# A change to a kernel

A Trainium2 kernel in raw Bass. Each change is traced through the code before it is run; then its result is given, and at the end why.

## The inputs

From the reference program:

~~~python
D_MODEL = 1024
BATCH = 1
SEQ = 512
DEPTH = 1
RET_HEADS = 8
RET_DK = 64
RET_DV = 128
RET_CHUNK = 128
DIFF_HEADS = 8
DIFF_DK = 64
DIFF_DV = 2 * DIFF_DK
Q_BLOCK = 128
EPS = 1e-6
RET_QK = RET_HEADS * RET_DK
RET_V = RET_HEADS * RET_DV
DIFF_QK = DIFF_HEADS * 2 * DIFF_DK
DIFF_V = DIFF_HEADS * DIFF_DV
IN_SPLITS = (RET_QK, RET_QK, RET_V, RET_V, DIFF_QK, DIFF_QK, DIFF_V, DIFF_V, D_MODEL, D_MODEL)
N_IN = 2 * RET_QK + 2 * RET_V + 2 * DIFF_QK + 2 * DIFF_V + 2 * D_MODEL
D_MIX = D_MODEL
A_HEAD_DIM = 64
A_HEADS = (D_MIX // 2) // A_HEAD_DIM
A_WIDTH = A_HEADS * A_HEAD_DIM
DILATED_PATTERNS = ((128, 1), (512, 4), (2048, 16))
BLOCK = 128
B_HEADS = 8
QK_NOPE_DIM = 64
QK_ROPE_DIM = 32
V_HEAD_DIM = (D_MIX - A_WIDTH) // B_HEADS
B_WIDTH = B_HEADS * V_HEAD_DIM
Q_LORA_RANK = 256
KV_LORA_RANK = 128
ROPE_THETA = 10000.0
REL_BUCKETS = 32
REL_MAX_DISTANCE = 2048
IN_COLS = sum(IN_SPLITS_2)
_drawn_inputs = setup_inputs
def setup_inputs(seed=0):
    out = dict(first_inputs(seed))
    for name, value in second_inputs(seed + 1).items():
        if name != "x":
            out[name + "_2"] = value
    return out
def setup_inputs(seed=0):
    import zlib
    import numpy as np
    out = dict(_drawn_inputs(seed))
    spreads = {}
    factors = {'norm_g': 3.206,
     'ret_norm_g': 8.0,
     'diff_q_norm_g': 8.0,
     'diff_k_norm_g': 8.0,
     'diff_lq1': 200.0,
     'diff_lk1': 53.648,
     'diff_lq2': 8.0,
     'diff_lk2': 8.0,
     'diff_sub_norm_g': 8.0,
     'rel_bias_2': 8.0,
     'norm_gain_2': 6.105,
     'a_q_gain_2': 8.0,
     'a_k_gain_2': 8.0,
     'q_c_gain_2': 8.0,
     'kv_c_gain_2': 8.0,
     'qn_gain_2': 8.0,
     'qr_gain_2': 8.0,
     'kn_gain_2': 8.0,
     'kr_gain_2': 8.0}
    for name, (base, spread) in spreads.items():
        noise = np.random.default_rng([zlib.crc32(name.encode()), seed]).standard_normal(out[name].shape)
        drawn = base * np.exp(spread * noise) if base else spread * noise
        out[name] = __import__('jax').numpy.asarray(drawn.astype(out[name].dtype))
    for name, factor in factors.items():
        out[name] = (out[name] * factor).astype(out[name].dtype)
    return out
~~~

## The kernel

This version passes the check below. Parts that the changes do not touch are left out, as marked.

~~~python
from contextlib import ExitStack
import numpy as np
import concourse.bass as bass
from concourse import mybir
F32 = mybir.dt.float32
F32R = mybir.dt.float32r
I32 = mybir.dt.int32
ALU = mybir.AluOpType
ACT = mybir.ActivationFunctionType
AX = mybir.AxisListType
P = 128
S = 512
D = 1024
TT = S // P
KD = D // P
EPS = 1e-6
MASKED = -1.0e30
RH, RDK, RDV = 8, 64, 128
H, DK, DV = 8, 64, 128
N_IN = 9216
A_W = 512
QL, KVL, ROPE, NOPE = 256, 128, 32, 64
IN2 = 4 * A_W + QL + KVL + ROPE + A_W
LAM_INIT = 0.8 - 0.6
MLA_K = NOPE + ROPE
RAW_SLOTS, CHUNK = 2, 2
SPLIT_SLOTS = 4
NCOL = 44
TOP = 3.0e38
Z_CQ, Z_KCAT, Z_QLAT = 1536, 1536, 2304
RSQRT_MAGIC = 1597463007.0
ROUND_MAGIC = 1.5 * 2.0 ** 23
TWO_PI_PARTS = (6.28125, 0.00193023681640625, 5.0663948059082e-06, 9.8371e-10)
def plan():
    g = []
    g += [("w_in", 512 * i, 512, KD, "copy", 512 * i) for i in range(4)]
    g += [("w_in", 7168 + 512 * i, 512, KD, "tanh", 512 * i) for i in range(2)]
    g += [("w_in", 2048 + 512 * i, 512, KD, "gate", 512 * i) for i in range(2)]
    g += [("ret_w_o", 512 * i, 512, KD, "mix", 512 * i) for i in range(2)]
    for i in range(2):
        g += [("w_in", 3072 + 1024 * j + 512 * i, 512, KD, "copy", 1024 * j + 512 * i) for j in range(3)]
        g += [("w_in", 6144 + 512 * i, 512, KD, "gate_d", 512 * i)]
    g += [("w_in", 8192 + 512 * i, 512, KD, "tanh", 512 * i) for i in range(2)]
    g += [("diff_w_o", 512 * i, 512, KD, "mixadd", 512 * i) for i in range(2)]
    g += [("w_out", 512 * i, 512, KD, "residual", 512 * i) for i in range(2)]
    g += [("w_in_2", 2048, 416, KD, "copy", Z_CQ)]
    g += [("w_in_2", 512 * i, 512, KD, "copy", 512 * i) for i in range(2)]
    g += [("w_uq_2", 384 * i, 384, QL // P, "copy", Z_QLAT + 384 * i) for i in range(2)]
    g += [("w_ukv_2", 512 * i, 512, KVL // P, "copykv", 512 * i) for i in range(2)]
    g += [("w_in_2", 1024, 512, KD, "copy", 1024)]
    g += [("w_in_2", 1536, 512, KD, "gateT", 0), ("w_in_2", 2464, 512, KD, "gateT", 512)]
    g += [("w_out_2", 512 * i, 512, KD, "residual", 512 * i) for i in range(2)]
    return g
GROUPS = plan()
NG = len(GROUPS)
NK = [g[3] for g in GROUPS]
SLAB0 = [sum(NK[:i]) for i in range(NG)]
GROUP_OF = [g for g in range(NG) for _ in range(NK[g])]
CHUNKS = [(g, k, min(CHUNK, NK[g] - k)) for g in range(NG) for k in range(0, NK[g], CHUNK)]
CHUNK_OF = [c for c, (_, _, n) in enumerate(CHUNKS) for _ in range(n)]
CHUNK_START = [SLAB0[g] + k for g, k, _ in CHUNKS]
BY_ACT = [g[4] in ("copy", "copykv", "tanh") for g in GROUPS]
G_RET_OUT, G_DIFF_OUT, G_OUT, G_LAYER2, G_UQ, G_UKV, G_OUT2 = 8, 20, 22, 24, 27, 29, 34
G_ROW, G_LAM, G_RET0, G_RET, G_LAT, G_CT, G_KHEADS, G_QHEADS, G_ATT2 = 1, 2, 3, 4, 24, 25, 30, 31, 33
G_QD, G_DIFF, G_DIFF0, G_DIFF1 = 10, 13, 13, 19
HEAD_NORM = {10: 0, 11: 1024, 14: 512, 15: 1536, 25: 0, 26: 512}
TURNED = {0: ("x", "h", 0), G_RET_OUT: ("o", "o", 8), G_DIFF_OUT: ("o", "o", 16), G_OUT: ("m", "h", 41),
          G_LAYER2: ("x", "h", 24)}
TURN0 = {g: KD * i for i, g in enumerate(TURNED)}
EARLY = (G_RET_OUT, G_DIFF_OUT, G_OUT)
DIFF_FIRST, DIFF_SECOND, DIFF_THIRD, DIFF_LAST = 10, 116, 160, 208
def diff_due(v):
# ... lines 73 to 82 stand in the diff
        return 0
    return min(ATT_STEPS, -(-ATT_STEPS * (v + 1 - ATT_WAIT) // (ATT_SLOTS - ATT_WAIT)))
def att_jobs():
    jobs = [("q", 0, 0), ("q", 0, 1), ("s", 0)]
    for n in range(ATT_STEPS):
        if n + 1 < 64:
            jobs.append(("s", n + 1))
        if 0 <= n - 3 < 64:
            jobs.append(("t", n - 3))
        if turned_at(n) is not None:
            jobs.append(("q", *turned_at(n)))
    return jobs
def turned_at(n):
    h = (n + 6) // 4
    if n % 4 not in (0, 2) or h >= 16 or (h < 8 and h % 2):
        return None
    return (h // 2 if h < 8 else h - 4, int(n % 4 == 0))
def in_diff(g):
    return G_DIFF0 <= g <= G_DIFF1
def in_att(g):
    return G_ATT2 <= g <= G_OUT2
def in_steps(g):
    return in_diff(g) or in_att(g)
def normed_in(g):
    return in_diff(g) and g - 1 in HEAD_NORM and g - 1 > G_DIFF
NORMED_INPUT = [g[0] in ("w_in", "w_in_2") for g in GROUPS]
def shape_constants():
    f = np.float32
    lg = np.log1p(-np.exp2(f(-5.0) - np.arange(RH, dtype=f))).astype(f)
    pos = np.arange(P, dtype=f)
    rel = pos[None, :] - pos[:, None]
    decay_t = np.where(rel[None] >= 0, np.exp(np.maximum(rel, 0)[None] * lg[:, None, None]), 0).astype(f)
    k_decay = np.exp((P - 1.0 - pos)[:, None] * lg[None]).astype(f)
    q_decay = np.exp((pos + 1.0)[:, None] * lg[None]).astype(f)
    chunk = np.exp(P * lg).astype(f)
    chunk_cols = np.stack([np.repeat(chunk[2 * p:2 * p + 2], RDK) for p in range(RH // 2)], 1)
    dist = (pos[:, None] + (S - P) - np.arange(S, dtype=f)[None]).astype(f)
    alibi = np.where(dist >= 0, -dist, f(MASKED) * 256).astype(f)
    causal = np.where(dist >= 0, 0, f(MASKED)).astype(f)
    d = np.arange(640) - (P - 1)
    dd = np.maximum(d, 0)
    large = 16 + (np.log(np.maximum(dd, 1).astype(f) / f(16)) / f(np.log(128.0)) * f(16)).astype(np.int32)
    bucket = np.where(dd < 16, dd, np.minimum(large, 31))
    count = sum(((dd % r == 0) & (dd // r <= w // r)).astype(int) for w, r in ((128, 1), (512, 4), (2048, 16)))
    valid = (d >= 0) & (count > 0)
    onehot = ((bucket[None] == np.arange(32)[:, None]) & valid[None]).astype(f)
    logc = np.where(valid, np.log(np.maximum(count, 1)), MASKED).astype(f)
    inv_freq = (10000.0 ** (-np.arange(0, ROPE, 2, dtype=np.float64) / ROPE)).astype(f)
    small = np.concatenate([k_decay, q_decay, chunk_cols, np.tile(inv_freq[None], (P, 1))], 1).astype(f)
    return {
        "c_ident": np.eye(P, dtype=f),
        "c_decay": np.ascontiguousarray(decay_t.transpose(1, 0, 2)).reshape(P, RH * P),
        "c_small": np.ascontiguousarray(small),
        "c_alibi": alibi, "c_causal": causal, "c_onehot": onehot,
        "c_logc": np.tile(logc[None], (H, 1)).astype(f),
    }
def build(nc, a):
    with ExitStack() as ctx:
        def sb(name, shape, dt, scope=ctx):
            return scope.enter_context(nc.sbuf_tensor(name, shape, dt))
        def sem(name):
            return ctx.enter_context(nc.semaphore(name))
# ... lines 145 to 380 left out
        def _(act):
# ... lines 382 to 427 left out
                                       scale=rms[:, 0, 1, t:t + 1]).then_inc(th_ready, 1)
                    count["th"] += 1
            def turned(dst, gain):
                act.wait_ge(t_ready, count["t"] + 1)
                act.activation(dst, A[count["t"] % 4][:, :], ACT.Copy, scale=gain).then_inc(t_hi, 1)
                count["t"] += 1
            def row_squares(layer):
                for t in range(TT):
                    if layer:
                        act.wait_ge(z_by_dve, dve_evacs[G_LAYER2])
                        act.wait_ge(t_lo, 32)
                    c = 4 * layer + t
                    act.activation(o_sb[:, t, :], x_sb[:, t, :], ACT.Square,
                                   accum_out=acc[:, c:c + 1]).then_inc(acc_ready, 1)
            def retention(stage):
                def turned_q(p):
                    act.wait_ge(r_t, turn_job("q", p) + 1)
                    for hh in range(2):
                        rows = slice(RDK * hh, RDK * (hh + 1))
                        last = act.copy(ret_queries(p)[rows, hh, :], A[2][rows, :])
                    last.then_inc(r_turned, 1)
                def turned_k(p):
                    act.wait_ge(r_t, turn_job("k", p) + 1)
                    act.activation(rk[:, p % 2, :], A[2][:, :], ACT.Copy, scale=RDK ** -0.5).then_inc(r_turned, 1)
                pairs = RH // 2
                if stage == 1:
                    act.wait_ge(q_zeros, 2)
                    turned_q(0)
                if stage == 2:
                    turned_k(0)
                if stage == 3:
                    turned_k(1)
                if stage == 5:
                    turned_q(1)
                for p in range(1, pairs + 1) if stage == KD else ():
                    if p + 1 < pairs:
                        turned_k(p + 1)
                    for hh in range(2):
                        h = 2 * (p - 1) + hh
                        act.wait_ge(r_i, 2 * p)
                        act.copy(o_sb[:, :, RDV * h:RDV * (h + 1)],
                                 Z[hh][:, :].rearrange("p (t e) -> p t e", t=TT)).then_inc(r_xe, 1)
                        if hh == 0 and p + 1 < pairs:
                            turned_q(p + 1)
            def diff_queries(w):
                act.wait_ge(qk_t, 2 * w + 1)
                act.activation(qT_hi[:, w % 2, :], diff_qk_bank(w, 0)[:, :], ACT.Copy,
                               scale=gains(DIFF, w)[0]).then_inc(qk_hi, 1)
            def diff_keys(w):
                act.wait_ge(qk_t, 2 * w + 2)
                act.activation(kT_hi[:, w % 2, :], diff_qk_bank(w, 1)[:, :], ACT.Copy,
                               scale=gains(DIFF, w)[1]).then_inc(qk_hi, 1)
            def diff():
                N = 4 * H
                for n in range(N + 4):
                    h, i = divmod(n, 4)
                    if n < N:
                        for j in range(2):
                            act.wait_ge(s_max, 2 * n + j + 1)
                            p = prob_at(DIFF, j, n, P * (i + 1))
                            act.activation(p, p, ACT.Exp, bias=nmax[:, j, n:n + 1], scale=-1.0,
                                           accum_out=rsum[:, n, j:j + 1]).then_inc(s_exp, 1)
# ... lines 490 to 496 stand in the diff
                        for t in range(TT):
                            c = 32 + H * t + hd
                            act.activation(prob[:, 1, 0, P * t:P * (t + 1)], A[3][:, DV * t:DV * (t + 1)], ACT.Square,
                                           accum_out=stat[:, c:c + 1]).then_inc(o_squared, 1)
                    yield
            def att_qk(w, i):
                job, K = ATT2["j0"] + w, rows_of(ATT2, w)
                src, gain = bank2["q", w, i], gains(ATT2, w)[i]
                act.wait_ge(qk_t, 2 * job + i + 1)
                if i == 0 and w < H // 2:
                    for hh in range(2):
                        rows = slice(DK * hh, DK * (hh + 1))
                        last = act.activation(pair_queries(w)[0][rows, hh, :], src[rows, :], ACT.Copy, scale=gain[rows, :])
                    last.then_inc(qk_hi, 1)
                    return
                act.activation((qT_hi, kT_hi)[i][0:K, w % 2, :], src[0:K, :], ACT.Copy, scale=gain).then_inc(qk_hi, 1)
            def split_pair(p):
                act.wait_ge(head_gated, p + 1)
                slab_freed(act, SLAB0[G_ATT2] + p)
                act.copy(hT_hi[:, p, :], gateT[:, p, :]).then_inc(pair_hi, 1)
            def attention():
                ph, N = ATT2, 8 * H
                for n in range(ATT_STEPS):
                    h, i = divmod(n, 4)
                    if 0 <= n - 4 < N and n % 2 == 0:
                        m = n - 4
                        wm = P * (m % 4 + 1)
                        act.wait_ge(p_t, ph["n0"] + m + 1)
                        if m >= 4:
                            act.wait_ge(o_mm, ph["n0"] + m - 3)
                        act.copy(pT[:, m % 4, 0:wm], bank2["t", m][:, 0:wm]).then_inc(p_by_act, 1)
                    if n < N:
                        p0 = prob_at(ph, 0, n, P * (i + 1))
                        act.wait_ge(s_max, set_count(ph, n) + 1)
                        act.activation(p0, p0, ACT.Exp, bias=nmax[:, 0, n % 32:n % 32 + 1], scale=-1.0,
                                       accum_out=rsum[:, n % 32, 0:1]).then_inc(s_exp, 1)
                        if i == 3 and h + 2 < H:
                            act.dma_start(bias[:, h % 2, :], dilated_bias(h + 2)).then_inc(dil_in[h % 2], 16)
                    if n and turned_at(n - 1):
                        att_qk(*turned_at(n - 1))
                    if n >= 14 and n % 8 == 6:
                        split_pair((n - 14) // 8)
                    yield
            def att_slot(g, k, steps):
                v = TT * (KD * (g - G_ATT2) + k)
                for t in range(TT):
                    if t == 1:
                        hi(SLAB0[g] + k + 3)
                    if 31 <= v + t < 35:
                        take(G_ATT2, v + t - 31)
                    for _ in range(att_due(v + t) - att_due(v + t - 1)):
                        next(steps)
            def diff_slot(g, k, steps):
                s, v = SLAB0[g] + k, TT * (KD * (g - G_DIFF0) + k)
                hi(s + 3)
                if g == G_DIFF0 and k == 1:
                    diff_queries(0)
                    diff_keys(0)
                if g + 1 in EARLY and k >= 4:
                    turned(turn_dst[TURNED[g + 1][1]][0][:, k - 4, :], turn_gain(g + 1, k - 4))
                for t in range(TT):
# ... lines 558 to 633 left out
        def _(pool):
# ... lines 635 to 667 left out
                    pool.wait_ge(z_by_act, 16)
                    decayed_keys(0)
                if stage == 3:
                    decayed_keys(1)
                for p in range(1, RH // 2 + 1) if stage == KD else ():
                    if p + 1 < RH // 2:
                        decayed_keys(p + 1)
                    for hh in range(2):
                        h = 2 * (p - 1) + hh
                        pool.wait_ge(r_o, h + 1)
                        square(o_sb[:, :, RDV * h:RDV * (h + 1)], 512)
            def query_square(i):
                t, half = divmod(i, 2)
                square(z_sb[:, t, Z_QLAT + 384 * half:Z_QLAT + 384 * (half + 1)], 384, squares2)
            def head_square(g, t):
                c0 = HEAD_NORM[g]
                pool.wait_ge(z_by_act, act_evacs[g] + t + 1)
                square(z_sb[:, t, c0:c0 + 512], 512, squares2)
            def key_square(t):
                pool.wait_ge(z_by_act, act_evacs[G_KHEADS + 1])
                square(m_sb[:, t, :].rearrange("p (h e) -> p h e", h=H)[:, :, 0:NOPE], 512, squares2)
            def latent_queries(step):
                if step == 0:
                    pool.wait_ge(latent, 3)
                rope = q4[:, :, :, NOPE:MLA_K]
                half = ROPE // 2
                t1, t2 = rope[:, :, :, 0:half], rope[:, :, :, half:ROPE]
                spare = m_sb[:, :, :].rearrange("p t (h e) -> p t h e", h=H)
                a1, a2 = spare[:, :, :, 0:half], spare[:, :, :, half:ROPE]
                sin = sin_k.unsqueeze(2).broadcast_to([P, TT, H, half])
                cos = cos_k.unsqueeze(2).broadcast_to([P, TT, H, half])
                t = step % TT
                if step < 3 * TT:
                    if step < TT:
                        q, f = q4[:, t, :, 0:NOPE], rstd[:, 8 * t:8 * t + 8].unsqueeze(2).broadcast_to([P, H, NOPE])
                    elif step < 2 * TT:
                        q, f = rope[:, t, :, :], rstd[:, 32 + 8 * t:40 + 8 * t].unsqueeze(2).broadcast_to([P, H, ROPE])
                    else:
                        q, f = rope[:, t, :, :], rope_g[:, 0, :].unsqueeze(1).broadcast_to([P, H, ROPE])
                    link(pool.tensor_tensor(q, q, f, ALU.mult))
                    return
                out, x, y, op = ((a1, t1, sin, ALU.mult), (a2, t2, sin, ALU.mult), (t1, t1, cos, ALU.mult),
                                 (t2, t2, cos, ALU.mult), (t1, t1, a2, ALU.subtract), (t2, t2, a1, ALU.add))[step - 3 * TT]
                last = pool.tensor_tensor(out, x, y, op)
                if step < 3 * TT + 5:
                    link(last)
                else:
                    last.then_inc(q_latent, 1)
            def diff_bias(h):
                if h >= 2:
                    pool.wait_ge(s_max, 8 * (h - 1))
                else:
                    pool.wait_ge(sq_used, RH + 2 * TT)
                pool.tensor_scalar(bias[:, h % 2, :], dist[:, :], 2.0 ** -h, 0.5, ALU.mult,
                                   ALU.mult).then_inc(bias_r, 1)
            def diff():
                N = 4 * H
                for n in range(N + 4):
                    h, i = divmod(n, 4)
                    if 1 <= n < N + 1:
                        m = n - 1
                        pool.wait_ge(s_inv, m + 1)
# ... lines 730 to 737 stand in the diff
            def split_pair(p):
                pool.wait_ge(pair_hi, p + 1)
                pool.tensor_tensor(hT_lo[:, p, :], gateT[:, p, :], hT_hi[:, p, :], ALU.subtract).then_inc(pair_lo, 1)
            def attention():
                ph, N = ATT2, 8 * H
                for n in range(ATT_STEPS):
                    h, i = divmod(n, 4)
                    if 10 <= n < 19:
                        latent_queries(2 * n - 20)
                        latent_queries(2 * n - 19)
                    if 0 <= n - 2 < N:
                        m = n - 2
                        pool.wait_ge(s_inv, ph["n0"] + m + 1)
                        p0 = prob_at(ph, 0, m, P * (m % 4 + 1))
                        pool.tensor_scalar(p0, p0, rinv[:, m % 32, 0:1], 0.5, ALU.mult, ALU.mult).then_inc(s_scaled, 1)
                    if n >= 14 and n % 8 == 6:
                        split_pair((n - 14) // 8)
                    yield
            def att_slot(g, k, steps):
                v = TT * (KD * (g - G_ATT2) + k)
                for t in range(TT):
                    if t == 1:
                        lo(SLAB0[g] + k + 3)
                    for _ in range(att_due(v + t) - att_due(v + t - 1)):
                        next(steps)
            def diff_slot(g, k, steps):
                v = TT * (KD * (g - G_DIFF0) + k)
                lo(SLAB0[g] + k + 3)
                if g == G_DIFF0 and k == 1:
                    diff_bias(0)
                for half in range(2):
                    if normed_in(g) and k < 2:
                        c0, t = HEAD_NORM[g - 1], 2 * k + half
                        pool.wait_ge(z_by_act, act_evacs[g - 1] + t + 1)
                        square(z_sb[:, t, c0:c0 + 512], 512, squares_d)
                    for _ in range(diff_due(v + 2 * half + 1) - diff_due(v + 2 * half - 1)):
                        next(steps)
            steps, steps2 = diff(), attention()
            for g in range(NG + 1):
                n = NK[g] if g < NG else 0
                for k in range(0 if g and in_steps(g - 1) else min(n, 3)):
                    lo(SLAB0[g] + k)
                    if g == G_UQ + 1:
                        head_square(G_CT + 1, k)
                    if G_UKV <= g < G_UKV + 2:
                        head_square(G_CT + 1, 2 + g - G_UKV)
                    if g == G_QHEADS + 1:
                        query_square(1 + k)
                if g and g - 1 == G_RET0:
                    retention(0)
                if g and g - 1 == G_RET:
                    retention(KD)
                if in_diff(g):
                    for k in range(KD):
                        diff_slot(g, k, steps)
                    continue
                if in_att(g):
                    for k in range(KD):
                        att_slot(g, k, steps2)
                    continue
                for k in range(3, n):
                    lo(SLAB0[g] + k)
# ... lines 800 to 815 left out
        def _(dve):
# ... lines 817 to 858 left out
            def head_scale(c0):
                dve.wait_ge(sq_used, count["sq"])
                link(dve.tensor_scalar(rs_a[:, 0:32], stat[:, 0:32], 1.0 / DK, EPS, ALU.mult, ALU.add))
                for part in range(4):
                    rsqrt(32, (part,))
                    if part < 3:
                        yield
                for t in range(TT):
                    yield
# ... lines 868 to 870 left out
                yield
# ... lines 872 to 914 left out
            def take_gates(g, lag):
                k0 = GROUPS[g][5] // P
                for t in range(TT + lag):
# ... lines 918 to 928 left out
                    yield
            def diff_heads_normed(half):
# ... lines 931 to 936 left out
                for part in range(4):
                    rsqrt(16, (part,))
                    if part < 3:
                        yield
                r4 = rstd[:, 0:16].rearrange("p (t h) -> p t h", t=TT)
                link(dve.tensor_tensor(r4, r4, rms[:, 0, 0, :].unsqueeze(2).broadcast_to([P, TT, H // 2]), ALU.mult))
                for t in range(TT):
                    yield
# ... lines 945 to 947 left out
                yield
# ... lines 949 to 994 left out
                                              ALU.mult).then_inc(r_pf, 1)
                    if p == 0:
                        states(p)
                    if p:
                        for hh in range(2):
                            h = 2 * (p - 1) + hh
                            dve.wait_ge(r_xe, h + 1)
                            dve.wait_ge(r_x, h + 1)
                            o = o_sb[:, 1:TT, RDV * h:RDV * (h + 1)]
                            dve.scalar_tensor_tensor(o, Z[2 + hh][:, P:S].rearrange("p (t e) -> p t e", t=3),
                                                     qdec_c[:, h:h + 1], o, ALU.mult, ALU.add).then_inc(r_o, 1)
                    if p > 1:
                        head_sums(p - 2)
                head_sums(pairs - 1)
                scale_heads()
            def diff_queries(w):
                dve.wait_ge(qk_hi, 2 * w + 1)
                dve.scalar_tensor_tensor(qT_lo[:, w % 2, :], diff_qk_bank(w, 0)[:, :], gains(DIFF, w)[0],
                                         qT_hi[:, w % 2, :], ALU.mult, ALU.subtract).then_inc(qk_lo, 1)
            def diff_keys(w):
                dve.wait_ge(qk_hi, 2 * w + 2)
                dve.scalar_tensor_tensor(kT_lo[:, w % 2, :], diff_qk_bank(w, 1)[:, :], gains(DIFF, w)[1],
                                         kT_hi[:, w % 2, :], ALU.mult, ALU.subtract).then_inc(qk_lo, 1)
            def diff():
                N = 4 * H
                for n in range(N + 4):
                    h, i = divmod(n, 4)
                    if 1 <= n < N + 1:
                        dve.wait_ge(s_exp, 2 * n)
                        dve.reciprocal(rinv[:, n - 1, 0:2], rsum[:, n - 1, 0:2]).then_inc(s_inv, 1)
                    if n < N:
                        w = P * (i + 1)
                        if i == 0:
                            dve.wait_ge(bias_r, h + 1)
                        if n >= 4:
                            dve.wait_ge(p_t, n - 3)
                        for j in range(2):
                            dve.wait_ge(s_mm, 2 * n + j + 1)
                            dve.tensor_tensor_reduce(prob_at(DIFF, j, n, w), A[j][:, 0:w], bias[:, h % 2, S - w:S], -1.0,
                                                     TOP, ALU.add, ALU.min, nmax[:, j, n:n + 1]).then_inc(s_max, 1)
                    if 0 <= n - LAG < N:
                        m = n - LAG
                        wm = P * (m % 4 + 1)
                        dve.wait_ge(p_t, m + 1)
                        if m >= 4:
                            dve.wait_ge(o_mm, m - 3)
                        dve.tensor_copy(pT[:, m % 4, 0:wm], A[2][:, 0:wm]).then_inc(p_lo, 1)
                    if i == 3 and n >= 7:
                        hd = h - 1
                        dve.wait_ge(o_squared, TT * (hd + 1))
                        if hd % (H // 2) == 0:
                            dve.wait_ge(z_by_dve, dve_evacs[(G_DIFF0 + 4 if hd else G_DIFF0) + 1])
                        o = o_sb[:, :, DV * hd:DV * (hd + 1)]
                        dve.tensor_tensor(o, A[3][:, :].rearrange("p (t e) -> p t e", t=TT), o,
                                          ALU.mult).then_inc(o_out, 1)
                    if 1 <= n < N + 1:
                        m = n - 1
                        wm = P * (m % 4 + 1)
                        dve.wait_ge(s_scaled, m + 1)
                        p0 = prob_at(DIFF, 0, m, wm)
                        dve.scalar_tensor_tensor(p0, p0, rinv[:, m, 0:1], prob_at(DIFF, 1, m, wm), ALU.mult,
                                                 ALU.add).then_inc(s_comb, 1)
# ... lines 1057 to 1063 stand in the diff
                if g == G_DIFF0 and k == 1:
                    diff_queries(0)
                    diff_keys(0)
                for t in range(TT):
                    if normed_in(g) and 2 <= TT * k + t <= 8 and t % 2 == 0:
                        head_sums(2 * k + t // 2 - 1, squares_d)
                    for _ in range(diff_due(v + t) - diff_due(v + t - 1)):
                        next(steps)
                    if normed_in(g) and k in (3, 4):
                        next(norms[g])
                    if g == G_DIFF0 + 4 and k in (5, 6):
                        next(norms["first"])
                    if g == G_DIFF1 and k in (5, 6):
                        next(norms["second"])
                    if k == KD - 1:
                        take(g, t)
                if g + 1 in EARLY and k >= 4:
                    d_hi, d_lo = turn_dst[TURNED[g + 1][1]]
                    turned(d_lo[:, k - 4, :], d_hi[:, k - 4, :], turn_gain(g + 1, k - 4))
            def att_qk(w, i):
                job, K = ATT2["j0"] + w, rows_of(ATT2, w)
                src, gain = bank2["q", w, i], gains(ATT2, w)[i]
                dve.wait_ge(qk_hi, 2 * job + i + 1)
                if i == 0 and w < H // 2:
                    q_hi, q_lo = pair_queries(w)
                    for hh in range(2):
                        rows = slice(DK * hh, DK * (hh + 1))
                        last = dve.scalar_tensor_tensor(q_lo[rows, hh, :], src[rows, :], gain[rows, :], q_hi[rows, hh, :],
                                                        ALU.mult, ALU.subtract)
                    last.then_inc(qk_lo, 1)
                    return
                lo_, hi_ = ((qT_lo, qT_hi), (kT_lo, kT_hi))[i]
                dve.scalar_tensor_tensor(lo_[0:K, w % 2, :], src[0:K, :], gain, hi_[0:K, w % 2, :],
                                         ALU.mult, ALU.subtract).then_inc(qk_lo, 1)
            def query_zeros():
                for part in (*pair_queries(0), *pair_queries(1)):
                    for hh in range(2):
                        rows = slice(DK * (1 - hh), DK * (2 - hh))
                        last = dve.tensor_scalar(part[rows, hh, :].rearrange("p (a b) -> p a b", a=TT),
                                                 ident[rows, :].unsqueeze(1).broadcast_to([DK, TT, P]), 0.0, 1.0,
                                                 ALU.mult, ALU.mult)
                    last.then_inc(q_zeros, 1)
            def attention(late):
                ph, N = ATT2, 8 * H
                def scores(n):
                    h, i = divmod(n, 4)
                    w = P * (i + 1)
                    if i == 0:
                        if h < H:
                            dve.wait_ge(dil_in[h % 2], 16 * (h // 2 + 1))
                        elif h == H:
                            dve.wait_ge(causal_in, 16)
                    b = bias[:, h % 2, w - 1::-1] if h < H else dist[:, S - w:S]
                    if n >= 8:
                        dve.wait_ge(p_t, ph["n0"] + n - 7)
                    dve.wait_ge(s_mm, set_count(ph, n) + 1)
                    dve.tensor_tensor_reduce(prob_at(ph, 0, n, w), bank2["s", n][:, 0:w], b, -1.0, TOP,
                                             ALU.add, ALU.min, nmax[:, 0, n % 32:n % 32 + 1]).then_inc(s_max, 1)
                for n in range(ATT_STEPS):
                    if n >= 2 and turned_at(n - 2):
                        att_qk(*turned_at(n - 2))
                    if n < N:
                        scores(n)
                    if 0 <= n - 4 < N and n % 2:
# ... lines 1128 to 1135 left out
                    if 1 <= n < N + 1:
# ... lines 1137 to 1144 left out
                    yield
# ... lines 1146 to 1213 left out
            def late_norms():
                query_sums(6)
                yield
                query_sums(7)
                yield
                for part in range(4):
                    query_norms(part)
                    yield
# ... lines 1222 to 1308 left out
        def _(pe):
# ... lines 1310 to 1322 left out
            def retention(stage):
# ... lines 1324 to 1335 left out
                def scores(p):
                    q = ret_queries(p)
                    pe.wait_ge(r_turned, 2 * p + 2)
                    for i in range(2):
                        if p:
                            pe.wait_ge(r_pf, 2 * p - 1 + i)
                        for c in (2 * i, 2 * i + 1):
                            cc = slice(P * c, P * (c + 1))
                            last = pe.matmul(A[i][:, 256 * (c % 2):256 * (c % 2 + 1)], rk[:, p % 2, cc], q[:, :, cc],
                                             start=True, stop=True)
                        last.then_inc(r_s, 1)
# ... lines 1347 to 1362 left out
                if stage == 3:
                    pe.wait_ge(row_ready, 1)
                    scores(0)
# ... lines 1366 to 1373 left out
                for p in range(1, pairs + 1) if stage == KD else ():
                    if p < pairs:
                        scores(p)
# ... lines 1377 to 1388 left out
                            last.then_inc(r_i, 1)
                    if p + 1 < pairs:
                        turn_pair(2 * p + 2)
                    pe.wait_ge(r_sf, po + 1)
                    for hh in range(2):
                        if po:
                            pe.wait_ge(r_o, 2 * po - 1 + hh)
                        for c in range(1, TT):
                            cc = slice(P * c, P * (c + 1))
                            last = pe.matmul(Z[2 + hh][:, cc], q[:, hh, cc], st_f[:, po % 2, c - 1, :], start=True, stop=True)
                        last.then_inc(r_x, 1)
                    if p + 1 < pairs:
                        turn_pair(2 * p + 3)
                        updates(p + 1)
            def diff_turn(w, i):
                c0 = q_cols(DIFF, w)[i]
                if 4 * w - 4 + i > 0:
                    pe.wait_ge(p_lo, 4 * w - 4 + i)
                if w == H // 2:
                    pe.wait_ge(head_normed, 12 + 4 * i)
                for t in range(TT):
                    last = pe.transpose(diff_qk_bank(w, i)[:, P * t:P * (t + 1)], z_sb[:, t, c0:c0 + P], ident[:, :])
                last.then_inc(qk_t, 1)
            def diff():
                N = 4 * H
                def scores(n):
                    h, i = divmod(n, 4)
                    w, qq = P * (i + 1), slice(P * i, P * (i + 1))
                    pe.wait_ge(qk_lo, 2 * h + 2)
                    if n:
                        pe.wait_ge(s_max, 2 * n)
                    for q, k, first, done in ((qT_hi, kT_hi, True, False), (qT_hi, kT_lo, False, False),
                                              (qT_lo, kT_hi, False, True)):
                        for j in range(2):
                            rows = slice(DK * j, DK * (j + 1))
                            last = pe.matmul(A[j][:, 0:w], q[rows, h % 2, qq], k[rows, h % 2, 0:w], start=first, stop=done)
                            if done:
                                last.then_inc(s_mm, 1)
                def outputs(m):
                    hm, im = divmod(m, 4)
                    pe.wait_ge(p_lo, m + 1)
                    pe.wait_ge(z_by_act, act_evacs[G_DIFF0 if hm < H // 2 else G_DIFF0 + 4])
                    if im == 0 and hm:
                        pe.wait_ge(o_out, hm)
                    v = v_cols(DIFF, hm)
                    for kb in range(im + 1):
                        kk = slice(P * kb, P * (kb + 1))
                        last = pe.matmul(A[3][:, DV * im:DV * (im + 1)], pT[:, m % 4, kk], v[:, kb, :],
                                         start=kb == 0, stop=kb == im)
                    last.then_inc(o_mm, 1)
                def turn_probs(m):
                    pe.wait_ge(s_comb, m + 1)
                    if m:
                        pe.wait_ge(p_lo, m)
                    job, mi = divmod(m + 1, 4)
                    if mi in (1, 2) and job + 1 < H:
                        pe.wait_ge(qk_lo, 2 * job + 2 + mi)
                    for kb in range(m % 4 + 1):
                        kk = slice(P * kb, P * (kb + 1))
                        last = pe.transpose(A[2][:, kk], prob_at(DIFF, 0, m, S)[:, kk], ident[:, :])
                    last.then_inc(p_t, 1)
                pe.wait_ge(lam_ready, 1)
# ... lines 1451 to 1456 stand in the diff
                        outputs(n - 3)
# ... lines 1458 to 1466 stand in the diff
            def bank_freed(job):
                j = jobs2.index(job) - 3
                if j < 0:
                    return
                kind, i = jobs2[j][0], jobs2[j][-1]
                if kind == "s":
                    pe.wait_ge(s_max, set_count(ATT2, i) + 1)
                elif kind == "q":
                    pe.wait_ge(qk_lo, 2 * (ATT2["j0"] + jobs2[j][1]) + i + 1)
                elif i % 2:
                    pe.wait_ge(p_by_dve, i // 2 + 1)
                else:
                    pe.wait_ge(p_by_act, i // 2 + 1)
            def att_qk(w, i):
                K, c0 = rows_of(ATT2, w), q_cols(ATT2, w)[i]
                bank_freed(("q", w, i))
                for t in range(TT):
                    last = pe.transpose(bank2["q", w, i][0:K, P * t:P * (t + 1)], z_sb[:, t, c0:c0 + K], ident[:, :])
                last.then_inc(qk_t, 1)
            def attention():
                ph, e, N = ATT2, 64, 8 * H
                def scores(n):
                    h, i = divmod(n, 4)
                    w, job = P * (i + 1), job_of(ph, h)
                    pe.wait_ge(qk_lo, 2 * (ph["j0"] + job) + 2)
                    bank_freed(("s", n))
                    qq = slice(P * i, P * (i + 1))
                    if h < H:
                        q_hi, q_lo = (part[:, h % 2, qq] for part in pair_queries(job))
                    else:
                        q_hi, q_lo = (part[0:MLA_K, job % 2, qq] for part in (qT_hi, qT_lo))
                    rows = slice(0, P if h < H else MLA_K)
                    last = mm3(bank2["s", n][:, 0:w], q_hi, q_lo, kT_hi[rows, job % 2, 0:w], kT_lo[rows, job % 2, 0:w],
                               True, True)
                    last.then_inc(s_mm, 1)
                def outputs(m):
                    hm, im = divmod(m, 4)
                    if m % 2:
                        pe.wait_ge(p_by_dve, m // 2 + 1)
                    else:
                        pe.wait_ge(p_by_act, m // 2 + 1)
                    if hm % 2 == 0 and im == 0 and hm:
                        pe.wait_ge(head_gated, hm // 2)
                    v = v_cols(ph, hm)
                    out = A[3][e * (hm % 2):e * (hm % 2 + 1), P * im:P * (im + 1)]
                    for kb in range(im + 1):
                        last = pe.matmul(out, v[:, kb, :], pT[:, m % 4, P * kb:P * (kb + 1)], start=kb == 0, stop=kb == im)
                    last.then_inc(o_mm, 1)
                def turn_probs(m):
                    pe.wait_ge(s_scaled, ph["n0"] + m + 1)
                    bank_freed(("t", m))
                    for kb in range(m % 4 + 1):
                        kk = slice(P * kb, P * (kb + 1))
                        last = pe.transpose(bank2["t", m][:, kk], prob_at(ph, 0, m, S)[:, kk], ident[:, :])
                    last.then_inc(p_t, 1)
                scores(0)
                for n in range(ATT_STEPS):
                    if n + 1 < N:
                        scores(n + 1)
                    if 0 <= n - 3 < N:
                        turn_probs(n - 3)
                    if turned_at(n):
# ... lines 1529 to 1532 left out
                    if 0 <= n - 5 < N:
                        outputs(n - 5)
                    yield
# ... lines 1536 to 1658 left out
~~~

## The check

Each version is built for the chip and then run in the instruction-level simulator with its race detector on. The run must end, and the outputs must be finite and agree with the reference within bounds. A version can fail by a data race, a semaphore race, a deadlock, NaN or inf, wrong values, a read of memory that it has not written, or a refusal by the build. The simulator fills memory that was never written with NaN and refuses most reads of bytes that still belong to an earlier tile. The race detector takes semaphore waits and drains, with what follows from them, as order. Queue order serves between TensorE's matmuls and transposes, except in the row-tile case below; on another engine it does not order a compute instruction's write after an earlier compute instruction's read, whatever the distance. It also counts as data races, when nothing orders them, two engines on one PSUM bank and 32-partition quadrant, reads included; two matmuls from different row tiles of one tiling mode into one bank and quadrant; and two Pool instructions in which different Q7 cores both read or both write the same 16 partitions, the cores being counted from each operand's start partition. A wait on an engine's compute instruction covers its earlier compute instructions. Most reads of SBUF or PSUM bytes last written under another tensor's name are refused, padding included.

## Change 1, to the kernel above

~~~diff
--- before.py
+++ after.py
@@ -73,10 +73,10 @@
     if v < DIFF_FIRST:
         return 0
     if v < DIFF_SECOND:
-        return 36 * (v - DIFF_FIRST + 1) // (DIFF_SECOND - DIFF_FIRST)
+        return 29 * (v - DIFF_FIRST + 1) // (DIFF_SECOND - DIFF_FIRST)
     if v < DIFF_THIRD:
-        return 36 + 22 * (v - DIFF_SECOND + 1) // (DIFF_THIRD - DIFF_SECOND)
-    return min(86, 58 + 28 * (v - DIFF_THIRD + 1) // (DIFF_LAST - DIFF_THIRD))
+        return 29 + 17 * (v - DIFF_SECOND + 1) // (DIFF_THIRD - DIFF_SECOND)
+    return min(72, 46 + 26 * (v - DIFF_THIRD + 1) // (DIFF_LAST - DIFF_THIRD))
 ATT_STEPS, ATT_WAIT, ATT_SLOTS = 71, 6, 58
 def att_due(v):
     if v < ATT_WAIT:
@@ -490,7 +490,6 @@
                     yield
                     if i in (1, 2) and h + 1 < H:
                         (diff_queries if i == 1 else diff_keys)(h + 1)
-                        yield
                     if i == 2 and n >= 6:
                         hd = (n - 6) // 4
                         act.wait_ge(o_mm, 4 * hd + 4)
@@ -730,8 +729,6 @@
                         p1 = prob_at(DIFF, 1, m, P * (m % 4 + 1))
                         pool.tensor_scalar(p1, p1, rinv[:, m, 1:2], lam[:, 0:1], ALU.mult, ALU.mult).then_inc(s_scaled, 1)
                     yield
-                    if i in (1, 2) and h + 1 < H:
-                        yield
                     if i == 2 and h + 1 < H:
                         diff_bias(h + 1)
                     yield
@@ -1057,7 +1054,6 @@
                     yield
                     if i in (1, 2) and h + 1 < H:
                         (diff_queries if i == 1 else diff_keys)(h + 1)
-                        yield
                     yield
             def diff_slot(g, k, steps, norms):
                 v = TT * (KD * (g - G_DIFF0) + k)
@@ -1451,6 +1447,8 @@
                 scores(0)
                 for n in range(N + 4):
                     h, i = divmod(n, 4)
+                    if n + 1 < N:
+                        scores(n + 1)
                     if 0 <= n - LAG < N:
                         turn_probs(n - LAG)
                     if 0 <= n - 3 < N and i != 3:
@@ -1458,9 +1456,6 @@
                     yield
                     if i in (1, 2) and h + 1 < H:
                         diff_turn(h + 1, i - 1)
-                        yield
-                    if n + 1 < N:
-                        scores(n + 1)
                     if 0 <= n - 3 < N and i == 3:
                         outputs(n - 3)
                     yield
~~~

### Trace

1. Hunks in order.
 - `diff_due`: totals 36/58/86 become 29/46/72 at the same slot bounds 116, 160, 208.
 - ACT `diff()`: the `yield` after `diff_queries`/`diff_keys` goes.
 - Pool `diff()`: the extra conditional `yield` before `diff_bias(h+1)` goes.
 - DVE `diff()`: the same `yield` goes.
 - PE `diff()`: `scores(n + 1)` moves from after `diff_turn` to the top of step n, and the extra `yield` goes. It touches A[0], A[1], qT/kT, s_mm, s_max and qk_lo.

2. Yield counts. N = 32, so n runs 0..35. Formerly 2·36 plus 14 extras (h = 0..6, i = 1, 2) gave 86; now 72. All four engines lose the same yield. At v = 207, 26·48//48 = 26 and 46 + 26 = 72, so every generator reaches its last yield. The first part of step n is call 2n+1 and the second part is call 2n+2 on every engine.

3. Can `scores(n+1)` overwrite scores not yet read? It does `pe.wait_ge(s_max, 2 * n)` with its own index, so scores(n+1) waits for 2n+2, after both j reductions of step n have read A[0] and A[1]. For n = 0, scores(1) waits for 2; for n = 30, scores(31) waits for 62. Each j keeps its own bank and row tile, and the transposes now behind it go to A[2]. The banks stay ordered.

4. Does the early wait stall PE for ever? DVE step n reduces after `s_exp, 2 * n` (ACT step n-1), `p_t, n - 3` (turn_probs(n-4)), `bias_r, h + 1` and `s_mm` of scores(n), issued at PE step n-1. LAG's definition is left out. `diff_turn` waits for p_lo 4w-4+i, which at step 4h+i+1 is the count n-1; with `dve.wait_ge(p_t, m + 1)` this points to LAG = 2. Then turn_probs(n-4) is PE step n-2. The pT copy needing turn_probs(n-2) follows the reductions in DVE step n, so scores(n+1) is released first. No cycle.

5. Head change, n = 4h+3: scores(4h+4) waits for qk_lo 2h+4. Its turns are at PE steps 4h+1 and 4h+2 and the DVE halves at the same steps, all earlier. For h = 0, scores(4) at step 3 needs qk_lo 4, given by `diff_keys(1)` at step 2.

6. Are qT/kT slots overwritten while read? Head h+1 uses the slot of head h-1, whose last scores(4h-1) precede diff_turn(h+1, 0) on PE. ACT waits for that turn's qk_t, which covers the earlier reads; DVE waits for qk_hi after it.

7. Turn buffer: diff_turn(1,0) at step 1 precedes turn_probs(0) at step 2, which waits for qk_lo 3. diff_turn(1,1) waits for p_lo 1. A middle case, diff_turn(4,0) at n = 13, waits for p_lo 12, the copy of m = 11 in DVE step 13, before DVE's second part. All hold without the lost yields.

8. A[3] and the square scratch. At n = 6 ACT waits for o_mm 4; outputs(3) is in PE's first part of step 6, before the turn ACT awaited. ACT then writes `prob[:, 1, 0, ...]`. The next write there, at ACT step 10, follows the o_squared wait at step 7. outputs(4), at step 7's second part, waits for o_out 1. No overlap appears.

9. Does the new pace outrun the slots?
 - diff_turn(4,0) is call 28, at v = 112. It needs head_normed 12; group 15's norm slots end at v = 83.
 - diff_turn(4,1) is call 30. The cap is 29 at v = 115, and call 30 comes at v = 118, while group 16's norms end at v = 115.
 - outputs(16) is call 40, v = 144; group 16 is taken by v = 127.
 - DVE's gate wait for head 4 is step 23, call 47, at v = 161; group 17 is taken at v = 156 to 159.
 - Norms "first" begin at v = 148; head 3's product is call 39, v = 141.
 - Head 0's gate wait is call 15, v = 64, after group 13's takes at v = 31.
 The early `turned` work starts at v = 208, after call 72.

10. Bias: `diff_bias(h+1)` waits for s_max 8h, so head h-1's reads are over. Call 8h+6 comes before DVE's call 8h+9. diff_bias(1) repeats the sq_used wait already met by diff_bias(0).

11. The PE slot body and norm bodies are left out, but same-numbered calls pair as before. The riskiest access is the earlier write of A[0]/A[1], closed by the s_max wait of step 3. The constants match the new call numbers exactly. The forecast is a pass.

Verdict before the run: it passes the check (chance of passing: 90 in 100).

### Result

The version passed the check. It also gave the right result on a Trainium2 chip.

## Why change 1 passed

A near version deadlocked:

~~~text
DeadlockException: Deadlock detected!
simulate(): machine quiescent with 28 timeline(s) still parked — deadlock:
  core 0 I-1221: parked on SemWait { wait: SyncWait { sync_type: semaphore, id: 123, ant_name: Some("z_by_dve"), wait_mode: sem_ge_imm, wait_value: Some(22), wait_reg: None }, receive_overhead_ns: 8 }
  core 0 I-223: parked on SemWait { wait: SyncWait { sync_type: semaphore, id: 119, ant_name: Some("lo_ready"), wait_mode: sem_ge_imm, wait_value: Some(148), wait_reg: None }, receive_overhead_ns: 0 }
[cut]
~~~

From that version to this one:

~~~diff
--- before.py
+++ after.py
@@ -76,6 +76,6 @@
         return 29 * (v - DIFF_FIRST + 1) // (DIFF_SECOND - DIFF_FIRST)
     if v < DIFF_THIRD:
-        return 29 + 19 * (v - DIFF_SECOND + 1) // (DIFF_THIRD - DIFF_SECOND)
-    return min(72, 48 + 24 * (v - DIFF_THIRD + 1) // (DIFF_LAST - DIFF_THIRD))
+        return 29 + 17 * (v - DIFF_SECOND + 1) // (DIFF_THIRD - DIFF_SECOND)
+    return min(72, 46 + 26 * (v - DIFF_THIRD + 1) // (DIFF_LAST - DIFF_THIRD))
 ATT_STEPS, ATT_WAIT, ATT_SLOTS = 71, 6, 58
 def att_due(v):
~~~

The tightest place is the pace of DVE's own steps against its own evacuations. Step 23 (head 4's product) is call 47 of the generator and waits on `dve_evacs[(G_DIFF0 + 4 if hd else G_DIFF0) + 1]`, that is, on the evacuation of group 17 (`gate_d`). DVE does that evacuation itself, with `take(g, t)` at v = 156 to 159. In each slot `next(steps)` comes before `take`.

Here `29 + 17 * (...)` reaches only 46 at v = 159, and `46 + 26 * (...)` gives 47 at v = 161, after all four takes.

The near version's `29 + 19 * (...)` gives 47 at v = 157 (19·42 // 44 = 18). DVE then waits for takes that stand later on its own queue: only t = 0 has been evacuated. The parked wait for `z_by_dve` 22 fits: groups 6 to 9 and 13 give 20 and t = 0 gives 21, so 22 is t = 1. This assumes one increment per evacuation, which the printed lines do not show. The message does not name the engine of I-1221; it is likely a waiter held up behind DVE, and `lo_ready` likely a further consequence. The deciding rule is that one queue cannot pass its own wait.

The trace in hindsight. Step 9 decided it: it put call 47 at v = 161 against takes at v = 156 to 159, the very margin that the near version loses. Its other numbers recount too: call 28 at v = 112, call 30 at 118, call 40 at 144, call 39 at 141, call 15 at 64. Steps 4 and 7 rested on LAG = 2, inferred and not printed. Step 11 named the earlier score write as riskiest, though the near version broke at the pace. The pass settles in the simulator the doubt about LAG and the left-out PE slot body; the chip gave the right result as well.

To carry over. When a change renumbers the calls of a paced generator, recompute the slot of each call that waits on work its own engine does later in the slot loop. Check that slot against the last such piece of work, including the order of the two inside one slot.
